# A change to a kernel

A Trainium2 kernel in Tile. Each change is traced through the code before it is run; then its result is given, and at the end why.

## The inputs

From the reference program:

~~~python
D_MODEL = 1024
BATCH = 1
SEQ = 512
DEPTH = 1
CHUNK = 64
D_MIX = D_MODEL
D_LRU = D_MIX // 2
D_SGU = D_MIX - D_LRU
LRU_HEADS = 8
LRU_HEAD_DIM = D_LRU // LRU_HEADS
CONV_WIDTH = 4
LRU_C = 8.0
SGU_HEADS = 8
SGU_HEAD_DIM = D_SGU // SGU_HEADS
SGU_BLOCK = 128
N_GROUPS = 4
EXPERTS_PER_GROUP = 8
N_EXPERTS = N_GROUPS * EXPERTS_PER_GROUP
TOP_K = 2
D_EXPERT = D_MODEL // 2
MOE_BLOCK = 512
EPS = 1e-6
kernel_name = "hybrid_rglru_gmlp_hmoe_block"
_drawn_inputs = setup_inputs
def setup_inputs(seed: int = 0) -> dict:
    key = jax.random.key(seed)
    ks = jax.random.split(key, 32)
    f32 = jnp.float32
    L = DEPTH
    nrm = lambda k, shape, scale: jax.random.normal(k, shape, f32) * scale
    gain = lambda k, shape: 1.0 + 0.01 * jax.random.normal(k, shape, f32)
    base = jax.random.uniform(ks[10], (L, D_LRU), f32, 0.9, 0.999) ** (1.0 / LRU_C)
    lru_lambda = jnp.log(base) - jnp.log1p(-base)
    return {
        "x": nrm(ks[0], (BATCH, SEQ, D_MODEL), 1.0),
        "c": nrm(ks[1], (BATCH, D_MODEL), 1.0),
        "ada_w": nrm(ks[2], (L, D_MODEL, 6 * D_MODEL), D_MODEL ** -0.5),
        "ada_b": nrm(ks[3], (L, 6 * D_MODEL), 0.01),
        "norm1_g": gain(ks[4], (L, D_MODEL)),
        "w_in": nrm(ks[5], (L, D_MODEL, 2 * D_MIX), D_MODEL ** -0.5),
        "conv_w": nrm(ks[6], (L, CONV_WIDTH, D_LRU), CONV_WIDTH ** -0.5),
        "conv_b": nrm(ks[7], (L, D_LRU), 0.01),
        "gate_a_w": nrm(ks[8], (L, LRU_HEADS, LRU_HEAD_DIM, LRU_HEAD_DIM), LRU_HEAD_DIM ** -0.5),
        "gate_a_b": nrm(ks[9], (L, D_LRU), 0.01),
        "gate_i_w": nrm(ks[11], (L, LRU_HEADS, LRU_HEAD_DIM, LRU_HEAD_DIM), LRU_HEAD_DIM ** -0.5),
        "gate_i_b": nrm(ks[12], (L, D_LRU), 0.01),
        "lru_lambda": lru_lambda,
        "sgu_ln_g": gain(ks[13], (L, D_SGU)),
        "sgu_ln_b": nrm(ks[14], (L, D_SGU), 0.01),
        "sgu_w": nrm(ks[15], (L, SGU_HEADS, SGU_BLOCK, SGU_BLOCK), SGU_BLOCK ** -0.5),
        "sgu_b": gain(ks[16], (L, SGU_HEADS, SGU_BLOCK)),
        "w_out": nrm(ks[17], (L, D_MIX, D_MODEL), D_MIX ** -0.5),
        "norm2_g": gain(ks[18], (L, D_MODEL)),
        "router_group_w": nrm(ks[19], (L, D_MODEL, N_GROUPS), D_MODEL ** -0.5),
        "router_group_b": nrm(ks[20], (L, N_GROUPS), 0.01),
        "router_expert_w": nrm(ks[21], (L, D_MODEL, N_EXPERTS), D_MODEL ** -0.5),
        "router_expert_b": nrm(ks[22], (L, N_EXPERTS), 0.01),
        "expert_w1": nrm(ks[23], (L, N_EXPERTS, D_MODEL, D_EXPERT), D_MODEL ** -0.5),
        "expert_w3": nrm(ks[24], (L, N_EXPERTS, D_MODEL, D_EXPERT), D_MODEL ** -0.5),
        "expert_w2": nrm(ks[25], (L, N_EXPERTS, D_EXPERT, D_MODEL), D_EXPERT ** -0.5),
        "final_g": gain(ks[26], (D_MODEL,)),
    }
def setup_inputs(seed=0):
    import zlib
    import numpy as np
    out = dict(_drawn_inputs(seed))
    spreads = {}
    factors = {'norm1_g': 12.86,
     'conv_b': 28.624,
     'gate_a_b': 64.0,
     'gate_i_b': 195.792,
     'sgu_ln_g': 200.0,
     'sgu_ln_b': 200.0,
     'sgu_b': 64.0,
     'norm2_g': 35.219,
     'router_group_b': 29.417,
     'router_expert_b': 118.173,
     'final_g': 164.374}
    for name, (base, spread) in spreads.items():
        noise = np.random.default_rng([zlib.crc32(name.encode()), seed]).standard_normal(out[name].shape)
        drawn = base * np.exp(spread * noise) if base else spread * noise
        out[name] = __import__('jax').numpy.asarray(drawn.astype(out[name].dtype))
    for name, factor in factors.items():
        out[name] = (out[name] * factor).astype(out[name].dtype)
    return out
~~~

## The kernel

This version passes the check below. Parts that the changes do not touch are left out, as marked.

~~~python
import numpy as np
import concourse.bass as bass
import concourse.tile as tile
from concourse import mybir
from concourse._compat import with_exitstack
from contextlib import ExitStack
F32 = mybir.dt.float32
F32R = mybir.dt.float32r
BF = mybir.dt.bfloat16
I32 = mybir.dt.int32
AF = mybir.ActivationFunctionType
OP = mybir.AluOpType
AX = mybir.AxisListType
P = 128
S, D, KD = 512, 1024, 8
NT = S // P
E, F, FC = 32, 512, 4
SLOT = 64
NP = E // 2
OVER_AT = 7
FB, FA = 4, 3
NOVER = S * 2 // (SLOT + 1)
WP, WQ = 5, 2
WARM = 18
EPS = 1e-6
@with_exitstack
def trunk(ctx, tc, a, out):
    nc = tc.nc
    sync, act, pool, dve, pe = nc.sync, nc.scalar, nc.gpsimd, nc.vector, nc.tensor
    ctx.enter_context(tc.manual_schedule(engines={mybir.EngineType.SP}))
    const = ctx.enter_context(tc.tile_pool(name="const", bufs=1))
    wp = ctx.enter_context(tc.tile_pool(name="wp", bufs=WP))
    small = ctx.enter_context(tc.tile_pool(name="small", bufs=2))
    psum = ctx.enter_context(tc.tile_pool(name="psum", bufs=2, space=bass.MemoryType.PSUM))
    ft = ctx.enter_context(tc.tile_pool(name="ft", bufs=2))
    front = ctx.enter_context(ExitStack())
    fp = front.enter_context(tc.tile_pool(name="fp", bufs=1))
    mixer = ctx.enter_context(ExitStack())
    fa = mixer.enter_context(tc.tile_pool(name="fa", bufs=1, side="right"))
    ring = ["h", "y", "c"]
    turn = [0]
    def bank(tag=None, shape=(P, 512), dt=F32):
        if tag is None:
            tag = ring[turn[0] % 3]
            turn[0] += 1
        return psum.tile(list(shape), dt, name=tag)
    def wtile(shape):
        return wp.tile(list(shape), F32, name="w8")
    def w8r():
        return ft.tile([P, 2, 2, 512], F32R, name="w8r", bufs=4)
    def t4(shape):
        return ft.tile(list(shape), F32, name="w8r", bufs=4)
    def t2(shape):
        return ft.tile(list(shape), F32, name="t2", bufs=6)
    def l8(dt=F32):
        return const.tile([P, 4, S], dt, name="l8", bufs=5)
    def split(hi, lo, src):
        act.activation(hi, src, AF.Copy)
        dve.tensor_tensor(lo, src, hi.bitcast(F32), op=OP.subtract)
    def three(o, w, x, first, last):
        pe.matmul(o, w[0], x[0], start=first, stop=False)
        pe.matmul(o, w[1], x[0], start=False, stop=False)
        pe.matmul(o, w[0], x[1], start=False, stop=last)
    def rep(v, n):
        return v.rearrange("p (a o) -> p a o", o=1).to_broadcast([P, v.shape[1], n])
    off = {}
    rows = []
    def load_rows(q, tile_, items):
        n = 0
        for name, ap in items:
            ap = ap.rearrange("(k p) -> k p", p=P)
            k = ap.shape[0]
            q.dma_start(tile_[n:n + k], ap)
            off[name] = n
            n += k
        return n
    by_hand = ctx.enter_context(ExitStack())
    by_hand.enter_context(tc.manual_schedule())
    rows_a = fa.tile([P, P], F32, name="rows_a")
    rows_b = fa.tile([P, P], F32, name="rows_b")
    pool.memset(rows_a, 0.0)
    pool.memset(rows_b, 0.0)
    rows_c = fa.tile([KD, P], F32, name="rows_c")
    x2 = const.tile([P, NT, D], F32, name="x2")
# ... lines 85 to 89 left out
    jp = fa.tile([P, P], F32, name="jp")
    pool.iota(jp, pattern=[[1, P]], base=0, channel_multiplier=-1, allow_small_or_imprecise_dtypes=True)
    ident = const.tile([P, P], F32, name="ident")
    dve.tensor_scalar(ident, jp, 0.0, None, op0=OP.is_equal)
    identr = const.tile([P, P], F32R, name="identr")
    dve.tensor_copy(identr, ident)
    before = fp.tile([P, P], BF, name="before")
    dve.tensor_scalar(before, jp, 0.0, None, op0=OP.is_gt)
    ones = fp.tile([P, P], BF, name="ones")
    dve.memset(ones, 1.0)
    onesf = fa.tile([P, 64], F32, name="onesf")
    dve.memset(onesf, 1.0)
    pidx = fa.tile([P, P], F32, name="pidx")
    pool.iota(pidx, pattern=[[0, P]], base=0, channel_multiplier=1, allow_small_or_imprecise_dtypes=True)
    slot = const.tile([P, P], F32, name="slot")
    pool.iota(slot, pattern=[[1, P]], base=1, channel_multiplier=0, allow_small_or_imprecise_dtypes=True)
    eidx = fp.tile([P, 1, E], F32, name="eidx")
    pool.iota(eidx, pattern=[[0, 1], [1, E]], base=0, channel_multiplier=0, allow_small_or_imprecise_dtypes=True)
    gidx = fp.tile([P, 4, 8], F32, name="gidx")
    pool.iota(gidx, pattern=[[1, 4], [0, 8]], base=0, channel_multiplier=0, allow_small_or_imprecise_dtypes=True)
    half = const.tile([P, 4], F32, name="half")
    for c in range(4):
        dve.tensor_scalar(half[:, c:c + 1], pidx[:, :1], 64.0, None, op0=OP.is_ge if c % 2 else OP.is_lt)
    onesq = fp.tile([P, P], F32, name="onesq")
    dve.memset(onesq, 1.0)
    quad = fa.tile([P, P], F32, name="quad")
# ... lines 116 to 118 left out
    eps = const.tile([P, 1], F32, name="eps")
# ... lines 120 to 123 left out
    class Ada:
        def __init__(self, pieces):
            self.pieces, self.sum = pieces, quad
        def load(self):
            n = len(self.pieces)
            step = (self.pieces[1] - self.pieces[0]) if n > 1 else 0
            w = a["ada_w"][0]
            self.w = []
            for kk in range(2):
                t = wtile((P, 4, 512))
                for q in range(n):
                    f = 512 // n
                    sync.dma_start(t[:, :, q * f:(q + 1) * f],
                                   w.rearrange("(k p) f -> p k f", p=P)[:, 4 * kk:4 * kk + 4,
                                                                       self.pieces[q]:self.pieces[q] + f])
                self.w.append(t)
        def mm(self, kk=None):
            if kk != 1:
                self.ps = bank("m")
            for k in range(KD) if kk is None else range(4 * kk, 4 * kk + 4):
                j = k % 4
                pe.matmul(self.ps[32 * j:32 * j + 32], crep[:, k, :], self.w[k // 4][:, j, :],
                          start=(k < 4), stop=(k >= 4), tile_position=(0, 32 * j))
            if kk != 0:
                self.m = t2((P, 512))
                act.activation(self.m, self.ps, AF.Copy)
        def add(self, eng):
            self.m, self.sum = t2((P, 512)), onesq
            if eng is dve:
                for k in range(KD):
                    w = self.w[k // 4][:, k % 4, :]
                    if k == 0:
                        dve.tensor_scalar(self.m, w, cond[:, 0:1], None, op0=OP.mult)
                    else:
                        dve.scalar_tensor_tensor(self.m, w, cond[:, k:k + 1], self.m, op0=OP.mult, op1=OP.add)
            else:
                for k in range(KD):
                    w = self.w[k // 4][:, k % 4, :]
                    act.activation(w, w, AF.Copy, scale=cond[:, k:k + 1])
                a, b = self.w
                pool.tensor_tensor(a, a, b, op=OP.add)
                pool.tensor_tensor(a[:, 0:2], a[:, 0:2], a[:, 2:4], op=OP.add)
                pool.tensor_tensor(self.m, a[:, 0], a[:, 1], op=OP.add)
        def columns(self):
            ps = bank("m", (P, 4))
            for q in range(4):
                pe.matmul(ps[:, q:q + 1], self.m[:, q * P:(q + 1) * P], self.sum[:, 0:1], start=True, stop=True)
            return ps
        def row(self, t):
            ps = bank("m")
            pe.matmul(ps, self.sum, self.m, start=True, stop=True)
            dve.tensor_tensor(t, ps, t, op=OP.add)
    class Block:
        def __init__(self, src):
            self.src, self.raw, self.r = src, [], []
        def load(self, kk):
            raw = wtile((P, 4, 512))
            sync.dma_start(raw, self.src[:, 4 * kk:4 * kk + 4, :])
            self.raw.append(raw)
        def split(self, k):
            raw = self.raw[k // 4][:, k % 4]
            if k % 2 == 0:
                self.parts = w8r()
            hi, lo = self.parts[:, k % 2, 0], self.parts[:, k % 2, 1]
            act.activation(hi, raw, AF.Copy)
            self.r.append((hi, lo))
            return lambda: dve.tensor_tensor(lo, raw, hi.bitcast(F32), op=OP.subtract)
    unit = [Ada((256 * q, 1024 + 256 * q)) for q in range(4)]
    unit += [Ada((2048,)), Ada((2560,))]
# ... lines 193 to 204 left out
    def spread(t, ap):
        sync.dma_start(t, bass.AP(tensor=ap.tensor, offset=ap.offset, ap=[[0, P], [1, t.shape[1]]]))
    sbb = fa.tile([P, 4, P], F32, name="sbb")
    src = a["sgu_b"][0].rearrange("(c h) i -> h c i", h=2)
    for h in range(2):
        s = src[h]
        sync.dma_start(sbb[64 * h:64 * h + 64],
                       bass.AP(tensor=s.tensor, offset=s.offset, ap=[[0, 64]] + [list(q) for q in s.ap]))
    for kk in range(2):
        b_v.load(kk)
    unit[4].load()
    gw = []
    for name in ("gate_a_w", "gate_i_w"):
        t = fa.tile([P, 4, P], F32, name=name)
        pool.memset(t, 0.0)
        src = a[name][0].rearrange("(c h) d e -> h d c e", h=2)
        for h in range(2):
            sync.dma_start(t[64 * h:64 * h + 64, :, 64 * h:64 * h + 64], src[h])
        gw.append(t)
    g1b = fp.tile([P, D], F32, name="g1b")
    spread(g1b, a["ada_b"][0, 2048:3072])
# ... lines 226 to 233 left out
    wr = fp.tile([P, KD, 40], F32, name="wr")
# ... lines 235 to 237 left out
    rb = fp.tile([P, 40], F32, name="rb")
# ... lines 239 to 241 left out
    g2b = const.tile([P, D], F32, name="g2b")
# ... lines 243 to 250 left out
    def rstd_of(ms):
        n = ms.shape[1]
        v = small.tile([P, n], F32, name=f"rs_v{n}")
        r = small.tile([P, n], F32, name=f"rs_r{n}")
        t = small.tile([P, n], F32, name=f"rs_t{n}")
# ... lines 256 to 261 left out
        dve.tensor_tensor(r, r, t, op=OP.mult)
        return r
    cond = fp.tile([P, KD], F32, name="cond")
    act.activation(cond, ident[:, 0:KD], AF.Silu)
    pt = bank("m", (P, KD))
    pe.transpose(pt, rows_c, ident[0:KD, 0:KD])
    act.activation(cond, pt, AF.Silu)
    crep = fa.tile([P, KD, 32], F32, name="crep")
    dve.tensor_copy(crep, rep(cond, 32))
    warm = fa.tile([P, 1], F32, name="warm")
    act.activation(warm, ident[:, 0:1], AF.Sqrt)
    def keep_warm(n):
        pt = bank("m", (P, P))
        for i in range(n):
            pe.matmul(pt, ident, ident, start=True, stop=True)
    keep_warm(WARM)
    cols_a = const.tile([P, P], F32, name="cols_a")
    cols_b = fa.tile([P, P], F32, name="cols_b")
    def ca(name, k, n=1):
        return cols_a[:, off[name] + k:off[name] + k + n]
    def cb_(name, k):
        return cols_b[:, off[name] + k:off[name] + k + 1]
    ss = fp.tile([P, NT], F32, name="ss")
    hl = const.tile([P, KD, S], F32R, name="b16l")
    hh = const.tile([P, KD, S], F32R, name="b16h")
# ... lines 287 to 289 left out
    def norm1(t):
        if t == 0:
            dve.scalar_tensor_tensor(xns[t], x2[:, t, :], 1.0 / D, x2[:, t, :], op0=OP.mult, op1=OP.mult,
                                     accum_out=ss[:, t:t + 1])
        else:
            act.activation(xns[t], x2[:, t, :], AF.Square, scale=1.0 / 32.0, accum_out=ss[:, t:t + 1])
        dve.tensor_scalar(xns[t], x2[:, t, :], rstd_of(ss[:, t:t + 1]), None, op0=OP.mult)
    def turn1(t):
        for kk in range(2):
            pt = bank(shape=(P, 4, P))
            for q in range(4):
                pe.transpose(pt[:, q, :], xns[t][:, (4 * kk + q) * P:(4 * kk + q + 1) * P], ident)
            turns.append(pt)
    def turned1(t):
        act.activation(hT[0][:, :, t * P:(t + 1) * P], turns[2 * t], AF.Copy)
        dve.tensor_copy(hT[1][:, :, t * P:(t + 1) * P], turns[2 * t + 1])
    s1 = const.tile([P, 2, KD], F32, name="s1")
    s2c = const.tile([P, 2, KD], F32, name="s2c")
    def modulate(u, q, s, gain, bias):
        ps = u.columns()
        t = small.tile([P, 2], F32, name="modt")
        dve.scalar_tensor_tensor(t, ps[:, 2:4], 1.0, ca("ada", bias + 8 + 2 * q, 2), op0=OP.add, op1=OP.add)
        dve.tensor_tensor(s[:, 1, 2 * q:2 * q + 2], ps[:, 0:2], ca("ada", bias + 2 * q, 2), op=OP.add)
        dve.tensor_tensor(s[:, 0, 2 * q:2 * q + 2], t, ca(gain, 2 * q, 2), op=OP.mult)
    def normed(k):
        hs = [(j, hT[j // 4][:, j % 4, :], s1[:, 0, j:j + 1], s1[:, 1, j:j + 1]) for j in (k, k + 1)]
        for j, h, g, b in hs:
            act.activation(hh[:, j, :], h, AF.Identity, scale=g, bias=b)
        for j, h, g, b in hs:
            dve.tensor_scalar(h, h, g, b, op0=OP.mult, op1=OP.add)
            dve.tensor_tensor(hl[:, j, :], h, hh[:, j, :].bitcast(F32), op=OP.subtract)
# ... lines 321 to 323 left out
    def high_to(n):
        while done[0] < min(n, len(flat)):
            b, k = flat[done[0]]
            rest.append(b.split(k))
            done[0] += 1
    def low():
        while rest:
            rest.pop(0)()
    def split_to(n):
        while done[0] < min(n, len(flat)):
            high_to(done[0] + 1)
            low()
    def proj_step(b, k, ps, cs=range(4)):
        w, x = b.r[k], (hh[:, k, :], hl[:, k, :])
        for n, (i, j) in enumerate(((0, 0), (1, 0), (0, 1))):
            for c in cs:
                sl = slice(c * P, (c + 1) * P)
                lhs, rhs = (x[j][:, sl], w[i]) if b is b_v else (w[i][:, sl], x[j])
                pe.matmul(ps[c], lhs, rhs, start=(k == 0 and n == 0), stop=(k == KD - 1 and n == 2))
    def banks4():
        return [bank() for c in range(4)]
    norm1(0)
    turn1(0)
# ... lines 347 to 349 left out
    pt = bank("m", (P, P))
    pe.transpose(pt, rows_a, ident)
    dve.tensor_copy(cols_a, pt)
    turned1(0)
# ... lines 354 to 367 left out
    ps = banks4()
# ... lines 369 to 383 left out
    pt = bank("m", (P, P))
    pe.transpose(pt, rows_b, ident)
    dve.tensor_copy(cols_b, pt)
    sw = [t2((P, 4, P)) for i in range(2)]
    for i in range(2):
        act.dma_start(sw[i], a["sgu_w"][0].rearrange("h i j -> i h j")[:, 4 * i:4 * i + 4, :])
# ... lines 390 to 396 left out
    split_to(12)
    by_hand.close()
    xr = l8()
    for c in range(4):
        act.activation(xr[:, c, :], ps[c], AF.Copy)
    wT = fa.tile([P, 8, P], F32, name="wT")
    for hp in range(2):
        pt = bank("m", (P, 4, P))
        for q in range(4):
            pe.transpose(pt[:, q, :], sw[hp][:, q, :], ident)
        dve.tensor_copy(wT[:, 4 * hp:4 * hp + 4, :], pt)
    dve.memset(wT[64:P, :, 0:64], 0.0)
    lam = cols_b[:, off["lam"]:off["lam"] + 4]
    sp = fa.tile([P, 10, 4], F32, name="sp")
# ... lines 411 to 427 left out
    hb = fa.tile([P, 8], F32, name="hb")
    dve.tensor_scalar(hb, cols_b[:, off["gab"]:off["gab"] + 8], 0.5, None, op0=OP.mult)
    xc = l8()
    def conv(c):
        dve.tensor_scalar(xc[:, c, :], xr[:, c, :], cb_("cw", 12 + c), cb_("cb", c), op0=OP.mult, op1=OP.add)
        for s in range(1, 4):
            dve.scalar_tensor_tensor(xc[:, c, s:], xr[:, c, :S - s], cb_("cw", 4 * (3 - s) + c), xc[:, c, s:],
                                     op0=OP.mult, op1=OP.add)
# ... lines 436 to 461 left out
    for c in range(4):
        for i, t in enumerate((ra, ia)):
            ps = bank("m")
            pe.matmul(ps, gw[i][:, c, :], xc[:, c, :], start=True, stop=True)
            act.activation(t[:, c, :], ps, AF.Sigmoid, bias=cb_('gab' if i==0 else 'gib', c))
    mv = fa.tile([P, NT, 2], F32, name="mv")
    for t in range(NT):
        st = small.tile([P, 6], F32, name="bst")
# ... lines 470 to 476 left out
    def lru_a(c):
        q, al, xi = t2s[c], ra[:, c, :], ia[:, c, :]
        dve.scalar_tensor_tensor(q, al, 1.0, q, op0=OP.add, op1=OP.mult)
        pool.tensor_scalar(al, q, -1.0, 1.0, op0=OP.mult, op1=OP.add)
        dve.tensor_tensor(xi, xi, xc[:, c, :], op=OP.mult)
        dve.scalar_tensor_tensor(q, al, 1.0, q, op0=OP.add, op1=OP.mult)
        act.activation(q, q, AF.Sqrt)
    def lru_b(c):
        q, al, xi = t2s[c], ra[:, c, :], ia[:, c, :]
        dve.tensor_tensor(xi, xi, q, op=OP.mult)
        dve.tensor_tensor_scan(xi, al, xi, 0.0, op0=OP.mult, op1=OP.add)
    ps = banks4()
# ... lines 489 to 506 left out
    for c in range(4):
        g = t2((P, S))
        act.activation(g, ps[c], AF.Gelu_apprx_tanh)
        gs.append(g)
    for c in range(4):
        lru_b(c)
# ... lines 513 to 517 left out
    ps = banks4()
# ... lines 519 to 529 left out
    split_to(36)
    yy.append([l8(F32R), l8(F32R)])
    for c in range(4):
        g = t2((P, S))
        act.activation(g, ps[c], AF.Gelu_apprx_tanh)
        sT = bank("m", (P, NT, P))
        for t in range(NT):
            for h in range(2):
                hd = 2 * c + h
                pe.matmul(sT[64 * h:64 * h + 64, t, :], vn[:, t, hd * 64:hd * 64 + 64], wT[:, hd, :],
                          start=True, stop=True, tile_position=(0, 64 * h))
        sv = t2((P, NT, P))
        dve.scalar_tensor_tensor(sv, sT, cb_("lng", c),
                                 sbb[:, c, :].rearrange("p (o i) -> p o i", o=1).to_broadcast([P, NT, P]),
                                 op0=OP.mult, op1=OP.add)
        dve.tensor_tensor(g, g, sv.rearrange("p t i -> p (t i)"), op=OP.mult)
        split(yy[1][0][:, c, :], yy[1][1][:, c, :], g)
    mixer.close()
    wq = ctx.enter_context(tc.tile_pool(name="wq", bufs=WQ, side="right"))
    nh = const.tile([P, NT, D], F32R, name="b16h")
    nl = const.tile([P, NT, D], F32R, name="b16l")
    def out_step(hf, t, k, ps):
        y, sl = yy[k // 4], slice(t * P, (t + 1) * P)
        three(ps, (y[0][:, k % 4, sl], y[1][:, k % 4, sl]), b_o[hf].r[k], k == 0, k == KD - 1)
    def out_add(hf, t, ps):
        cs = slice(hf * 512, (hf + 1) * 512)
        mx = t2((P, 512))
        dve.tensor_tensor(mx, ps, g1b[:, cs], op=OP.mult)
        dve.tensor_tensor(x2[:, t, cs], x2[:, t, cs], mx, op=OP.add)
    ss2 = fp.tile([P, NT, 2], F32, name="ss2")
    xTs = [[None, None] for t in range(NT)]
    def turned(hf, t):
        cs = slice(hf * 512, (hf + 1) * 512)
        pt = bank("m", (P, 4, P))
        for q in range(4):
            k = 4 * hf + q
            pe.transpose(pt[:, q, :], x2[:, t, k * P:(k + 1) * P], ident)
        xTs[t][hf] = t2((P, 4, P))
        act.activation(nl[:, t, cs], x2[:, t, cs], AF.Square, scale=1.0 / 32.0, accum_out=ss2[:, t, hf:hf + 1])
        act.activation(xTs[t][hf], pt, AF.Copy)
    ps = banks4()
    for k in range(KD):
# ... lines 572 to 587 left out
    a2, sh2 = s2c[:, 0], s2c[:, 1]
    brep = [t2((P, 4, P)) for kk in range(2)]
    for kk in range(2):
        dve.tensor_copy(brep[kk], rep(sh2[:, 4 * kk:4 * kk + 4], P))
    def logit_bias():
        ps = bank("m", (P, 40))
        for k in range(KD):
            pe.matmul(ps, brep[k // 4][:, k % 4, :], wr[:, k, :], start=(k == 0), stop=(k == KD - 1))
        dve.tensor_tensor(rb, ps, rb, op=OP.add)
        for k in range(KD):
            pool.tensor_scalar(wr[:, k, :], wr[:, k, :], a2[:, k:k + 1], None, op0=OP.mult)
    lg = fp.tile([P, NT, 40], F32, name="lg")
    rs2 = [None] * NT
    chosen = fp.tile([P, NT, E], BF, name="chosen")
    ohs = fp.tile([P, NT, 2, E], F32, name="ohs")
    gtop = fp.tile([P, NT, 8], F32, name="gtop")
    etop = fp.tile([P, NT, 8], F32, name="etop")
    rank = const.tile([P, NT, E], F32, name="rank")
    g4b = const.tile([P, 2, NT, 4 * SLOT], F32R, name="l8", bufs=5)
    lps = [None] * NT
    def logits(t, hf):
        if hf == 0:
            lps[t] = bank("m", (P, 40))
        for k in range(4 * hf, 4 * hf + 4):
            pe.matmul(lps[t], xTs[t][hf][:, k % 4, :], wr[:, k, :], start=(k == 0), stop=(k == KD - 1))
        if hf == 0:
            return
        s2 = small.tile([P, 1], F32, name="s2")
        dve.tensor_tensor(s2, ss2[:, t, 0:1], ss2[:, t, 1:2], op=OP.add)
        r = rstd_of(s2)
        rs2[t] = r
        dve.scalar_tensor_tensor(lg[:, t, :], lps[t], r, rb, op0=OP.mult, op1=OP.add)
        act.activation(nh[:, t, :], x2[:, t, :], AF.Copy, scale=r)
    def route(t):
        gl, el = lg[:, t, 0:8], lg[:, t, 8:40]
        gi = small.tile([P, 8], mybir.dt.uint32, name="gi")
        ei = small.tile([P, 8], mybir.dt.uint32, name="ei")
        other = small.tile([P, 4, 8], F32, name="other")
# ... lines 626 to 634 left out
    def ranks(t):
        ps = bank("m", (P, E))
        for tt in range(t):
            pe.matmul(ps, ones, chosen[:, tt, :], start=(tt == 0), stop=False)
        pe.matmul(ps, before, chosen[:, t, :], start=(t == 0), stop=True)
        dve.scalar_tensor_tensor(rank[:, t, :], ps, 1.0, chosen[:, t, :], op0=OP.add, op1=OP.mult)
        onehot(g4b[:, 0, t:t + 1, :], rank[:, t:t + 1, 0:4], 4, SLOT)
    def parts(t):
        for hf in range(2):
            cs = slice(hf * 512, (hf + 1) * 512)
            dve.scalar_tensor_tensor(nl[:, t, cs], x2[:, t, cs], rs2[t], nh[:, t, cs].bitcast(F32), op0=OP.mult,
                                     op1=OP.subtract)
    def onehot(g, rk, ne, ns):
        n = g.shape[1]
        dve.tensor_tensor(g.rearrange("p t (e i) -> p t e i", e=ne),
                          slot[:, :ns].rearrange("p (a b i) -> p a b i", a=1, b=1).to_broadcast([P, n, ne, ns]),
                          rk.rearrange("p t (e o) -> p t e o", o=1).to_broadcast([P, n, ne, ns]), op=OP.is_equal)
        return g
    g4s = [g4b[:, q % 2] for q in range(E // 4)]
    def gather0(t, i=None):
        if i is None:
            gather0(t, 0)
            gather0(t, 1)
        else:
            src = (nh, nl)[i]
            for k in range(KD):
                pe.matmul(acc[k // 2][:, k % 2, :], src[:, t, k * P:(k + 1) * P], g4s[0][:, t, :],
                          start=(t == 0 and i == 0 and k % 2 == 0), stop=(t == NT - 1 and i == 1),
                          skip_group_check=True)
    def scale_shift(o, ps, k):
        if k % 2:
            dve.tensor_scalar(o, ps, a2[:, k:k + 1], sh2[:, k:k + 1], op0=OP.mult, op1=OP.add)
        else:
            act.activation(o, ps, AF.Identity, scale=a2[:, k:k + 1], bias=sh2[:, k:k + 1])
    turned(0, 0)
    logit_bias()
    by_hand = ExitStack()
    by_hand.enter_context(tc.manual_schedule())
    for t in range(NT):
        ps = bank("h")
        for k in range(KD):
            out_step(1, t, k, ps)
            if k == 1 and t > 0:
                turned(1, t - 1)
            if k == 2 and t > 1:
                ranks(t - 2)
                parts(t - 2)
            if k == 4 and t > 0:
                logits(t - 1, 0)
                logits(t - 1, 1)
                route(t - 1)
            if k == 7 and t == NT - 1:
                logits(t, 0)
            if k == 6 and t < NT - 1:
                turned(0, t + 1)
        out_add(1, t, ps)
    ranks(NT - 2)
    parts(NT - 2)
    acc = [bank(tag, (P, 2, 4 * SLOT)) for tag in ("c", "c", "y", "y")]
    gather0(0, 0)
    turned(1, NT - 1)
    gather0(0, 1)
    logits(NT - 1, 1)
    gather0(1)
    gather0(2)
    route(NT - 1)
    ranks(NT - 1)
    parts(NT - 1)
    gather0(NT - 1)
    xT4b = [const.tile([P, KD, 4 * SLOT], F32, name="l8", bufs=5) for q in range(2)]
    xT4s = [xT4b[q % 2] for q in range(E // 4)]
    for k in range(KD):
        scale_shift(xT4s[0][:, k, :], acc[k // 2][:, k % 2, :], k)
    unit[11].row(g2b[:, 512:1024])
    by_hand.close()
    gd = fp.tile([P, NT, 4], F32, name="gd")
    gsum = fp.tile([P, NT], F32, name="gsum")
    wt = fp.tile([P, 5, NT], F32, name="wt")
    dve.tensor_tensor(gd, lg[:, :, 0:4], gtop[:, :, 0:1].to_broadcast([P, NT, 4]), op=OP.subtract)
    act.activation(gd, gd, AF.Exp)
    dve.tensor_tensor(wt[:, 0], etop[:, :, 1], etop[:, :, 0], op=OP.subtract)
    act.activation(wt[:, 0], wt[:, 0], AF.Exp)
    dve.tensor_reduce(gsum, gd, axis=AX.X, op=OP.add)
    dve.tensor_scalar(wt[:, 1], wt[:, 0], 1.0, None, op0=OP.add)
    dve.tensor_tensor(wt[:, 1], wt[:, 1], gsum, op=OP.mult)
    dve.reciprocal(wt[:, 3], wt[:, 1])
    dve.tensor_tensor(wt[:, 4], wt[:, 3], wt[:, 0], op=OP.mult)
    for i in range(2):
        dve.tensor_tensor(ohs[:, :, i, :], ohs[:, :, i, :], rep(wt[:, 3 + i], E), op=OP.mult)
    dve.tensor_tensor(ohs[:, :, 0, :], ohs[:, :, 0, :], ohs[:, :, 1, :], op=OP.add)
    wtp = const.tile([P, NT, 2, E], F32R, name="wtp")
    act.activation(wtp[:, :, 0, :], ohs[:, :, 0, :], AF.Copy)
    dve.tensor_tensor(wtp[:, :, 1, :], ohs[:, :, 0, :], wtp[:, :, 0, :].bitcast(F32), op=OP.subtract)
    ps = bank("m", (P, E))
    for tt in range(NT):
        pe.matmul(ps, ones, chosen[:, tt, :], start=(tt == 0), stop=(tt == NT - 1))
    nb = t2((P, 3, E))
    count = nb[:, 2]
    dve.tensor_copy(count, ps)
    dve.tensor_scalar(nb[:, 0], count, SLOT + 0.5, None, op0=OP.is_ge)
    for j in range(1, (S - SLOT + P - 1) // P):
        dve.tensor_scalar(nb[:, 1], count, SLOT + j * P + 0.5, None, op0=OP.is_ge)
        dve.tensor_tensor(nb[:, 0], nb[:, 0], nb[:, 1], op=OP.add)
    dve.memset(nb[:, 1], 1.0)
    upto = const.tile([P, 2, E], F32, name="upto")
    dve.tensor_tensor_scan(upto[:, 1], nb[:, 1], nb[:, 0], 0.0, op0=OP.mult, op1=OP.add)
    dve.tensor_tensor(upto[:, 0], upto[:, 1], nb[:, 0], op=OP.subtract)
    n_over = const.tile([P, 1], I32, name="n_over")
    dve.tensor_copy(n_over, upto[:, 1, E - 1:E])
    over_le = t2((P, NOVER, E))
    dve.tensor_tensor(over_le, upto[:, 1:2, :].to_broadcast([P, NOVER, E]),
                      rep(slot[:, 0:NOVER], E), op=OP.is_lt)
    over_e = fp.tile([P, NOVER], F32, name="over_e")
    dve.tensor_reduce(over_e, over_le, axis=AX.X, op=OP.add)
    over_id = const.tile([P, NOVER], I32, name="over_id")
    dve.tensor_scalar(over_id, over_e, E - 1.0, None, op0=OP.min)
    def gather_units(g, xT, ks):
        n = g.shape[2]
        hold = {}
        def unit(k, part):
            if part == 0:
                if k % 2 == 0 or "ps" not in hold:
                    hold["ps"] = bank("m", (P, 2, n))
                hold[k] = hold["ps"][:, k % 2, :]
            for t in (0, 1) if part == 0 else (2, 3):
                for i, src in enumerate((nh, nl)):
                    pe.matmul(hold[k], src[:, t, k * P:(k + 1) * P], g[:, t, :],
                              start=(t == 0 and i == 0), stop=(t == NT - 1 and i == 1))
            if part == 1:
                scale_shift(xT[:, k, :], hold[k], k)
        return [(lambda k=k, part=part: unit(k, part)) for k in ks for part in range(2)]
    ex = None
    def combine_units(cT, yh, yl):
        def unit(t, hf):
            cs = slice(hf * 512, (hf + 1) * 512)
            ps = bank("c")
            pe.matmul(ps, cT[:, t, :], yh[:, cs], start=True, stop=False)
            pe.matmul(ps, cT[:, t, :], yl[:, cs], start=False, stop=True)
            dve.tensor_tensor(x2[:, t, cs], x2[:, t, cs], ps, op=OP.add)
        return [(lambda t=t, hf=hf: unit(t, hf)) for hf in range(2) for t in range(NT)]
    def transposed_onehot(g, cT):
        pt = bank("m", (P, NT, P), F32R)
        for t in range(NT):
            pe.transpose(pt[:, t, :], g[:, t, :], identr)
        act.activation(cT, pt.bitcast(F32), AF.Copy)
    def hidden_t(gt):
        pt = bank("m", (P, FC, P))
        for q in range(FC):
            pe.transpose(pt[:, q, :], gt[:, q * P:(q + 1) * P], ident)
        gT = ex.tile([P, FC, P], F32, name="gT")
        act.activation(gT, pt, AF.Copy)
        return gT
    def expert_out(mm, yh, yl):
        for hf in range(2):
            y = bank("y")
            cs = slice(hf * 512, (hf + 1) * 512)
            mm(y, hf)
            yf = t2((P, 512))
            dve.tensor_tensor(yf, y, g2b[:, cs], op=OP.mult)
            split(yh[:, cs], yl[:, cs], yf)
    yb = const.tile([P, 2, D], F32R, name="l8", bufs=5)
    front.close()
    ex = ctx.enter_context(tc.tile_pool(name="ex", bufs=2))
    nload = [0]
    def slot8(shape):
        turn = nload[0] % (WP + WQ + 5)
        nload[0] += 1
        if turn < WP:
            return wtile(shape)
        if turn < WP + WQ:
            return wq.tile(list(shape), F32, name="w8q")
        if turn < WP + WQ + 4:
            return t4(shape)
        return const.tile(list(shape), F32, name="l8", bufs=5)
    def weights(src, n, f):
        r = []
        for kk in range(src.shape[0] // (n * P)):
            t = slot8((P, n, f))
            sync.dma_start(t, src.rearrange("(k p) f -> p k f", p=P)[:, n * kk:n * kk + n, :])
            r += [t[:, q, :] for q in range(n)]
        return r
    def weights2(name, pr, cs=slice(0, F)):
        r = [[], []]
        src = a[name][0, 2 * pr:2 * pr + 2].rearrange("e (k p) f -> p e k f", p=P)
        for kk in range(src.shape[2] // 2):
            t = slot8((P, 2, 2, F))
            for j in range(2):
                sync.dma_start(t[:, j], src[:, j, 2 * kk:2 * kk + 2, cs])
                r[j] += [t[:, j, q, :] for q in range(2)]
        return r
    def pair(pr, early, before_y, after):
        w1 = weights2("expert_w1", pr)
        w3 = weights2("expert_w3", pr)
        w2 = [weights2("expert_w2", pr, slice(hf * F, (hf + 1) * F)) for hf in range(2)]
        sl = slice((pr % 2) * 2 * SLOT, (pr % 2 + 1) * 2 * SLOT)
        g, xT = g4s[pr // 2][:, :, sl], xT4s[pr // 2][:, :, sl]
        def up(w):
            h = bank("h")
            for k in range(KD):
                for j in range(2):
                    pe.matmul(h[64 * j:64 * j + 64], xT[:, k, 64 * j:64 * j + 64], w[j][k],
                              start=(k == 0), stop=(k == KD - 1), tile_position=(0, 64 * j))
            return h
        h1 = up(w1)
        s = t2((P, F))
        act.activation(s, h1, AF.Silu)
        ps = bank("m", (P, 2, 2))
        for t in range(NT):
            pe.matmul(ps, g[:, t, :], wtp[:, t, :, 2 * pr:2 * pr + 2], start=(t == 0), stop=(t == NT - 1))
        ws = small.tile([P, 5], F32, name="ws")
        dve.scalar_tensor_tensor(ws[:, 0:4], ps.rearrange("p a b -> p (a b)"), 1.0, half, op0=OP.mult, op1=OP.mult,
                                 accum_out=ws[:, 4:5])
        cT = ex.tile([P, NT, P], F32R, name="cT")
        transposed_onehot(g, cT)
        for u in early:
            u()
        h3 = up(w3)
        gt = t2((P, F))
        dve.scalar_tensor_tensor(gt, s, ws[:, 4:5], h3, op0=OP.mult, op1=OP.mult)
        for u in before_y:
            u()
        gT = hidden_t(gt)
        for u in after:
            u()
        yh, yl = yb[:, 0], yb[:, 1]
        def mm(y, hf):
            for q in range(FC):
                for j in range(2):
                    pe.matmul(y[64 * j:64 * j + 64], gT[:, q, 64 * j:64 * j + 64], w2[hf][j][q],
                              start=(q == 0), stop=(q == FC - 1), tile_position=(0, 64 * j))
        expert_out(mm, yh, yl)
        return combine_units(cT, yh, yl)
    spare = [x.rearrange("p (h k) s -> p h (k s)", h=2) for x in xT4b]
    over_i = const.tile([P, 1], F32, name="over_i")
    def over_block(number, i):
        me = small.tile([P, 2, E], F32, name="me")
        v = small.tile([P, 8], F32, name="ov")
        dve.tensor_scalar(me[:, 0], upto[:, 0], over_i, None, op0=OP.is_le)
        dve.scalar_tensor_tensor(me[:, 0], upto[:, 1], over_i, me[:, 0], op0=OP.is_gt, op1=OP.mult)
        e = nc.values_load(over_id[0:1, number], engines=[mybir.EngineType.SP], min_val=0, max_val=E - 1)
        w1, w3, w2 = [weights(a[name][0, bass.ds(e, 1)].rearrange("e d f -> (e d) f"), n, f)
                      for name, n, f in (("expert_w1", 4, F), ("expert_w3", 4, F), ("expert_w2", 2, D))]
        dve.scalar_tensor_tensor(me[:, 1], upto[:, 0], 1.0, me[:, 0], op0=OP.mult, op1=OP.mult,
                                 accum_out=v[:, 1:2])
        dve.tensor_tensor(v[:, 2:3], over_i, v[:, 1:2], op=OP.subtract)
        dve.tensor_scalar(v[:, 2:3], v[:, 2:3], float(P), float(SLOT), op0=OP.mult, op1=OP.add)
        dve.tensor_scalar(over_i, over_i, 1.0, None, op0=OP.add)
        for t in range(NT):
            dve.scalar_tensor_tensor(me[:, 1], rank[:, t, :], 1.0, me[:, 0], op0=OP.mult, op1=OP.mult,
                                     accum_out=v[:, 4 + t:5 + t])
        dve.tensor_scalar(v[:, 4:8], v[:, 4:8], v[:, 2:3], None, op0=OP.subtract)
        g = g4b[:, i, :, 0:P]
        onehot(g, rep(v[:, 4:8], 1), 1, P)
        ps = bank("m", (P, 2, E))
        for t in range(NT):
            pe.matmul(ps, g[:, t, :], wtp[:, t, :, :], start=(t == 0), stop=(t == NT - 1))
        ws = small.tile([P, 2, E], F32, name="wso")
        wc = small.tile([P, 1], F32, name="wco")
        dve.scalar_tensor_tensor(ws, ps, 1.0,
                                 me[:, 0].rearrange("p (o e) -> p o e", o=1).to_broadcast([P, 2, E]),
                                 op0=OP.mult, op1=OP.mult, accum_out=wc)
        cT = ex.tile([P, NT, P], F32R, name="cT")
        transposed_onehot(g, cT)
        xe = spare[i][:, 0]
        for hf in range(2):
            cs = slice(hf * 512, (hf + 1) * 512)
            ps = bank("c")
            for t in range(NT):
                pe.matmul(ps, g[:, t, :], nh[:, t, cs], start=(t == 0), stop=False)
                pe.matmul(ps, g[:, t, :], nl[:, t, cs], start=False, stop=(t == NT - 1))
            act.activation(xe[:, cs], ps, AF.Copy)
        xT = spare[i][:, 1].rearrange("p (k s) -> p k s", k=KD)
        for k in range(KD):
            pt = bank("m", (P, P))
            pe.transpose(pt, xe[:, k * P:(k + 1) * P], ident)
            scale_shift(xT[:, k, :], pt, k)
        hs = []
        for w in (w1, w3):
            h = bank("h")
            for k in range(KD):
                pe.matmul(h, xT[:, k, :], w[k], start=(k == 0), stop=(k == KD - 1))
            hs.append(h)
        s = t2((P, F))
        act.activation(s, hs[0], AF.Silu)
        gt = t2((P, F))
        dve.scalar_tensor_tensor(gt, s, wc, hs[1], op0=OP.mult, op1=OP.mult)
        gT = hidden_t(gt)
        yh, yl = yb[:, 0], yb[:, 1]
        def mm(y, hf):
            for q in range(FC):
                pe.matmul(y, gT[:, q, :], w2[q][:, hf * F:(hf + 1) * F], start=(q == 0), stop=(q == FC - 1))
        expert_out(mm, yh, yl)
        for u in combine_units(cT, yh, yl):
            u()
    comb = []
    by_hand = ExitStack()
    by_hand.enter_context(tc.manual_schedule(engines={mybir.EngineType.PE}))
    for pr in range(NP):
        q = pr // 2
        if q + 1 < E // 4:
            if pr % 2 == 0:
                onehot(g4s[q + 1], rank[:, :, 4 * q + 4:4 * q + 8], 4, SLOT)
            gath = gather_units(g4s[q + 1], xT4s[q + 1], range(4 * (pr % 2), 4 * (pr % 2) + 4))
        else:
            gath = []
        fill = []
        for i in range(8):
            fill += comb[i:i + 1] + gath[i:i + 1]
        n = max(0, len(fill) - FB - FA)
        comb = pair(pr, fill[:n], fill[n:n + FB], fill[n + FB:])
        if pr == OVER_AT:
            by_hand.close()
            for u in comb:
                u()
            comb = []
            n = nc.values_load(n_over[0:1, :], min_val=0, max_val=NOVER)
            dve.memset(over_i, 0.0)
            with tc.If(n > 0):
                over_block(slice(0, 1), (pr // 2) % 2)
            n_more = n
            by_hand.enter_context(tc.manual_schedule(engines={mybir.EngineType.PE}))
    by_hand.close()
    for u in comb:
        u()
    dve.memset(over_i, 1.0)
    nload[0] = 0
    with tc.For_i(1, n_more, 1) as i:
        over_block(bass.ds(i, 1), 0)
    fg = spare[1][:, 0]
    ap = a["final_g"]
    act.dma_start(fg, bass.AP(tensor=ap.tensor, offset=ap.offset, ap=[[0, P], [1, D]]))
    fin = [spare[0][:, 0], spare[0][:, 1], spare[1][:, 1]]
    o = out[0].rearrange("(t p) d -> p t d", p=P)
    for t in range(NT):
        y = fin[t % 3]
        s2 = small.tile([P, 1], F32, name="s2")
        act.activation(y, x2[:, t, :], AF.Square, scale=1.0 / 32.0, accum_out=s2)
        r = rstd_of(s2)
        dve.scalar_tensor_tensor(y, x2[:, t, :], r, fg, op0=OP.mult, op1=OP.mult)
        sync.dma_start(o[:, t, :], y)
_INS = ["x", "c", "ada_w", "ada_b", "norm1_g", "w_in", "conv_w", "conv_b", "gate_a_w", "gate_a_b", "gate_i_w",
        "gate_i_b", "lru_lambda", "sgu_ln_g", "sgu_ln_b", "sgu_w", "sgu_b", "w_out", "norm2_g", "router_group_w",
        "router_group_b", "router_expert_w", "router_expert_b", "expert_w1", "expert_w3", "expert_w2", "final_g"]
def kernel(**inputs):
    import concourse.bacc as bacc
    from concourse.bass_utils import run_bass_kernel_spmd
    nc = bacc.Bacc("TRN2", target_bir_lowering=False, num_devices=1)
    arrays, aps = {}, {}
    for name in _INS:
        v = np.ascontiguousarray(inputs[name])
        arrays[f"in_{name}"] = v
        aps[name] = nc.dram_tensor(f"in_{name}", v.shape, mybir.dt.from_np(v.dtype), kind="ExternalInput").ap()
    out = nc.dram_tensor("out_0", (1, S, D), F32, kind="ExternalOutput").ap()
    with tile.TileContext(nc) as tc:
        trunk(tc, aps, out)
    r = run_bass_kernel_spmd(nc, [arrays], core_ids=[0])
    return r.results[0]["out_0"]
~~~

## The check

Each version is built for the chip and then run in the instruction-level simulator with its race detector on. The run must end, and the outputs must be finite and agree with the reference within bounds. A version can fail by a data race, a semaphore race, a deadlock, NaN or inf, wrong values, a read of memory that it has not written, or a refusal by the build. The simulator fills memory that was never written with NaN and refuses most reads of bytes that still belong to an earlier tile. Tile gives a tile its slot at its first write; tiles of one tag take their slots in the order in which the code first writes them, while other ready work may be reordered; a deadlock over slots is found when the kernel is built.

## Change 1, to the kernel above

~~~diff
--- before.py
+++ after.py
@@ -822,10 +822,12 @@
                 sync.dma_start(t[:, j], src[:, j, 2 * kk:2 * kk + 2, cs])
                 r[j] += [t[:, j, q, :] for q in range(2)]
         return r
-    def pair(pr, early, before_y, after):
+    def pair(pr, early, before_y, after, before_w2=None):
         w1 = weights2("expert_w1", pr)
         w3 = weights2("expert_w3", pr)
-        w2 = [weights2("expert_w2", pr, slice(hf * F, (hf + 1) * F)) for hf in range(2)]
+        def load2():
+            return [weights2("expert_w2", pr, slice(hf * F, (hf + 1) * F)) for hf in range(2)]
+        w2 = None if before_w2 else load2()
         sl = slice((pr % 2) * 2 * SLOT, (pr % 2 + 1) * 2 * SLOT)
         g, xT = g4s[pr // 2][:, :, sl], xT4s[pr // 2][:, :, sl]
         def up(w):
@@ -856,6 +858,9 @@
         gT = hidden_t(gt)
         for u in after:
             u()
+        if before_w2:
+            before_w2()
+            w2 = load2()
         yh, yl = yb[:, 0], yb[:, 1]
         def mm(y, hf):
             for q in range(FC):
@@ -866,14 +871,11 @@
         return combine_units(cT, yh, yl)
     spare = [x.rearrange("p (h k) s -> p h (k s)", h=2) for x in xT4b]
     over_i = const.tile([P, 1], F32, name="over_i")
-    def over_block(number, i):
+    def over_slots(i):
         me = small.tile([P, 2, E], F32, name="me")
         v = small.tile([P, 8], F32, name="ov")
         dve.tensor_scalar(me[:, 0], upto[:, 0], over_i, None, op0=OP.is_le)
         dve.scalar_tensor_tensor(me[:, 0], upto[:, 1], over_i, me[:, 0], op0=OP.is_gt, op1=OP.mult)
-        e = nc.values_load(over_id[0:1, number], engines=[mybir.EngineType.SP], min_val=0, max_val=E - 1)
-        w1, w3, w2 = [weights(a[name][0, bass.ds(e, 1)].rearrange("e d f -> (e d) f"), n, f)
-                      for name, n, f in (("expert_w1", 4, F), ("expert_w3", 4, F), ("expert_w2", 2, D))]
         dve.scalar_tensor_tensor(me[:, 1], upto[:, 0], 1.0, me[:, 0], op0=OP.mult, op1=OP.mult,
                                  accum_out=v[:, 1:2])
         dve.tensor_tensor(v[:, 2:3], over_i, v[:, 1:2], op=OP.subtract)
@@ -885,6 +887,8 @@
         dve.tensor_scalar(v[:, 4:8], v[:, 4:8], v[:, 2:3], None, op0=OP.subtract)
         g = g4b[:, i, :, 0:P]
         onehot(g, rep(v[:, 4:8], 1), 1, P)
+        return g, xT4b[i][:, :, 0:P], me
+    def over_gather(g, xT, me):
         ps = bank("m", (P, 2, E))
         for t in range(NT):
             pe.matmul(ps, g[:, t, :], wtp[:, t, :, :], start=(t == 0), stop=(t == NT - 1))
@@ -895,19 +899,26 @@
                                  op0=OP.mult, op1=OP.mult, accum_out=wc)
         cT = ex.tile([P, NT, P], F32R, name="cT")
         transposed_onehot(g, cT)
-        xe = spare[i][:, 0]
+        xe = []
         for hf in range(2):
             cs = slice(hf * 512, (hf + 1) * 512)
             ps = bank("c")
             for t in range(NT):
                 pe.matmul(ps, g[:, t, :], nh[:, t, cs], start=(t == 0), stop=False)
                 pe.matmul(ps, g[:, t, :], nl[:, t, cs], start=False, stop=(t == NT - 1))
-            act.activation(xe[:, cs], ps, AF.Copy)
-        xT = spare[i][:, 1].rearrange("p (k s) -> p k s", k=KD)
-        for k in range(KD):
-            pt = bank("m", (P, P))
-            pe.transpose(pt, xe[:, k * P:(k + 1) * P], ident)
-            scale_shift(xT[:, k, :], pt, k)
+            xe.append(t2((P, 512)))
+            act.activation(xe[hf], ps, AF.Copy)
+        for hf in range(2):
+            pt = bank("m", (P, 4, P))
+            for q in range(4):
+                pe.transpose(pt[:, q, :], xe[hf][:, q * P:(q + 1) * P], ident)
+            for q in range(4):
+                scale_shift(xT[:, 4 * hf + q, :], pt[:, q, :], 4 * hf + q)
+        return wc, cT
+    def over_block(number, xT, wc, cT):
+        e = nc.values_load(over_id[0:1, number], engines=[mybir.EngineType.SP], min_val=0, max_val=E - 1)
+        w1, w3, w2 = [weights(a[name][0, bass.ds(e, 1)].rearrange("e d f -> (e d) f"), n, f)
+                      for name, n, f in (("expert_w1", 4, F), ("expert_w3", 4, F), ("expert_w2", 2, D))]
         hs = []
         for w in (w1, w3):
             h = bank("h")
@@ -937,29 +948,28 @@
             gath = gather_units(g4s[q + 1], xT4s[q + 1], range(4 * (pr % 2), 4 * (pr % 2) + 4))
         else:
             gath = []
-        fill = []
-        for i in range(8):
-            fill += comb[i:i + 1] + gath[i:i + 1]
+        fill = comb + gath
         n = max(0, len(fill) - FB - FA)
-        comb = pair(pr, fill[:n], fill[n:n + FB], fill[n + FB:])
+        early, mid = fill[:n], None
         if pr == OVER_AT:
-            by_hand.close()
-            for u in comb:
-                u()
-            comb = []
-            n = nc.values_load(n_over[0:1, :], min_val=0, max_val=NOVER)
+            n_over_v = nc.values_load(n_over[0:1, :], min_val=0, max_val=NOVER)
             dve.memset(over_i, 0.0)
-            with tc.If(n > 0):
-                over_block(slice(0, 1), (pr // 2) % 2)
-            n_more = n
-            by_hand.enter_context(tc.manual_schedule(engines={mybir.EngineType.PE}))
+            over = over_slots(q % 2)
+            held = []
+            early.append(lambda: held.extend(over_gather(*over)))
+            def mid():
+                by_hand.close()
+                with tc.If(n_over_v > 0):
+                    over_block(slice(0, 1), over[1], *held)
+                by_hand.enter_context(tc.manual_schedule(engines={mybir.EngineType.PE}))
+        comb = pair(pr, early, fill[n:n + FB], fill[n + FB:], mid)
     by_hand.close()
     for u in comb:
         u()
-    dve.memset(over_i, 1.0)
     nload[0] = 0
-    with tc.For_i(1, n_more, 1) as i:
-        over_block(bass.ds(i, 1), 0)
+    with tc.For_i(1, n_over_v, 1) as i:
+        g, xT, me = over_slots(0)
+        over_block(bass.ds(i, 1), xT, *over_gather(g, xT, me))
     fg = spare[1][:, 0]
     ap = a["final_g"]
     act.dma_start(fg, bass.AP(tensor=ap.tensor, offset=ap.offset, ap=[[0, P], [1, D]]))
~~~

### Trace

1. The diff, in order.
- `pair`: new argument `before_w2`; with it the four `expert_w2` tiles are loaded after `after`, behind `before_w2()`. Touches `slot8` turns and the SP queue.
- `over_block` is split. `over_slots(i)` computes `me`, `v`, `over_i` and `g4b[:, i, :, 0:P]`, and returns `xT4b[i][:, :, 0:P]`.
- `over_gather` computes `wso`, `wco`, `cT`, two `t2` tiles for `xe`, two `m` banks of four transposes, and `xT`.
- `over_block(number, xT, wc, cT)` keeps the loads, the matmuls and the combine.
- Driver: `fill = comb + gath`; at pair 7 `over_slots` runs before the pair, `over_gather` ends `early`, and `mid` holds the `If`.
- Tail: `dve.memset(over_i, 1.0)` is gone; the loop calls all three parts.

2. Names. `mid` is None except at `pr == 7`, where `def mid()` binds it after `early, mid = fill[:n], None`. `held` is filled by `held.extend(over_gather(*over))` with `(wc, cT)`, and `over_gather(g, xT, me)` matches the triple returned. `mid` runs after `early`, so `*held` has two items. `n_over_v` is bound at pair 7 before the tail loop. No name is read early.

3. Is `over_i` right in the loop without the memset? It is set to 0.0 before `over_slots`, whose `dve.tensor_scalar(over_i, over_i, 1.0, ...)` now runs outside the `If`. It is 1.0 afterwards on both branches. Trip i=1 reads 1, trip i=2 reads 2. The removed line has been replaced by an unconditional increment.

4. Does the early one-hot overwrite columns still needed? At `pr = 7`, q = 3 and `q % 2` is 1, so it writes `g4b[:, 1, :, 0:128]`. Pair 7 has `sl` = 128:256. Columns 0:128 belonged to pair 6, whose `ws` matmuls and transposes were traced before; the gather from `g4s[3]` ran in pairs 4 and 5. The gather in pair 7 uses `g4s[4]`, index 0. The write is disjoint from the live columns and ordered behind the old readers.

5. The same for `xT`: `xT4b[1][:, :, 0:128]` was read by pair 6's two `up` calls. Pair 7 reads 128:256. `gath` of pair 7 writes `xT4b[0]`. Pair 8's gather into `xT4b[1]` comes after the `If` that reads it. A conservative dependency would only say: h1, then over writes, then h3, which agrees with PE order.

6. PSUM tag `m`, two slots. Pair 7: `comb` 8, `gath` 8, `len(fill)` 16, n = 9. `early` is eight combines, then unit (k=4, part 0), then `over_gather`. Unit (4,0) opens `hold["ps"]`, which stays live until (5,1). `over_gather` meanwhile opens four more `m` tiles: the weight product, the `cT` transposes, and two for `xe`. Would they need the held slot?
Slots come from a free pool, not by strict rotation. The front code confirms this: `lps[3]` is opened by `logits(t, 0)` at k == 7, then `ranks(NT - 2)` and `turned(1, NT - 1)` each open an `m` tile before `logits(NT - 1, 1)` finishes with it. So four successive tiles pass through the other slot, each freed by DVE or ACT without anything from the held one. No cycle.

7. Accumulation bits across that gap. The Trainium skill's PSUM page says a starting matmul clears bits over its own 2 KiB bank and written quadrants only. The held k=4 group sits in one bank and the over matmuls in others. Unit (5,0) starts in the same bank only after (4,1) stopped, and its clear leaves data. The sums survive.

8. `cT`, two slots in `ex`. Pair 7's takes the one left by pair 5. The over `cT` needs pair 6's, whose last readers are the eight combines. Under the old interleaving comb5 to comb7 came after `early`; with `comb + gath` all eight stand before the lambda on the manually ordered PE. Pair 8's `cT` is first written before pair 7's combines, but the over `cT` has been released after the `If`. This would have been a deadlock with the old order; `fill = comb + gath` closes it.

9. Other tags inside the pair. `gT`: pair 7's and the over block's, two slots. `t2`, six slots: `s`, `xe[0]`, `xe[1]`, then `gt`; later `s`, `gt`, `yf`. `h`: h1 and h3 are consumed before `mid`, freeing both. `c`: pair 6's combines are finished. `me`, `ov`, `wso`, `wco` have one live tile each. All fit.

10. Weight slots. A pair takes 4+4+4 = 12 turns, the over block 2+2+2 = 6. Pair 7: `w1` turns 0-3, `w3` 4-7; over 8, 9, 10, 11, 0, 1; `load2` 2, 3, 4, 5. Turns 0-3 reuse `w1` slots after h1, turns 4 and 5 `w3` slots after h3; both products precede `mid`. Pair 8 starts at turn 6, as with the old count of 18. In tag `l8`, `g4b`, two `xT4b` and `yb` take four slots, and turn 11 the fifth. SP order is `w1`, `w3`, over, `w2`, and none of the earlier work needs `w2`.

11. `yb` and `x2`. Pair 6's combines have read `yb` before `mid`. The over block writes `yb` and combines at once, then pair 7 writes it in `expert_out`, and its combines go to pair 8. Tracked accesses order these. The sum into `x2` only changes order.

12. Values when no expert overflows, since `over_gather` is now unconditional. `upto` is all 0, so `is_gt` gives `me` = 0, `v[:, 2]` = 64, `v[:, 4:8]` = -64; `slot` is 1..128, so `g` is zero. `xe` is zero, `xT` the shift, `wc` 0. All finite and unused. With overflow the arithmetic equals the old one; each `xe[hf]` holds columns of k = 4·hf+q, matching `scale_shift(..., 4 * hf + q)`.

13. Operands. Transposes are fp32, [128,128], four filling 2 KiB of one bank. ACT and DVE read slices of that bank alternately; Tile orders same-bank accesses. `xT[:, k, :]` is 128 adjacent elements. `values_load` for all engines now runs with PE manually ordered; SP already does such a load in that mode. `n_over` was written long before.

14. `wc` and `cT` are written outside the `If` and last read inside it. Their releases must hold on the untaken branch too; the printed lines show nothing against it. Manual mode is closed before the `If` and re-entered after, as formerly.

15. Weighing. No step reached a failure. The riskiest new access is the over `cT` in a two-slot tag during pair 7, closed by `fill = comb + gath` ahead of the appended lambda; next is the tile lifetime across the conditional. The forecast is that the version passes.

Verdict before the run: it passes the check (chance of passing: 82 in 100).

### Result

The version passed the check.

## Why change 1 passed

A near version deadlocked:

~~~text
DeadlockException: Deadlock detected!
Tile cT_3492 (needed by I-3498, InstActivation from kernel.py::779) is waiting for a slot of tag 'cT' (without tag= or offset=, a tile's tag is its name) of pool 'ex' (bufs=2); all of that tag's slots are held by cT_3230, cT_3438.
Tile m_3576 (needed by I-3577, InstMatmult from kernel.py::783) is waiting for a slot of tag 'm' (without tag= or offset=, a tile's tag is its name) of pool 'psum' (bufs=2); all of that tag's slots are held by m_3493, m_3558.
If the tiles on a line above must be live at the same time, raise bufs= for their tag or give some of them another tag.
  line 1000, in kernel: with tile.TileContext(nc) as tc:
~~~

From that version to this one:

~~~diff
--- before.py
+++ after.py
@@ -949,7 +949,5 @@
         else:
             gath = []
-        fill = []
-        for i in range(8):
-            fill += comb[i:i + 1] + gath[i:i + 1]
+        fill = comb + gath
         n = max(0, len(fill) - FB - FA)
         early, mid = fill[:n], None
~~~

The tightest place is tag `cT` of pool `ex`, with two slots. In pair 7, `over_gather` writes a third `cT` tile while pair 7's is still live, so it needs the slot of pair 6's. Pair 6's slot is freed only by its eight combines, and PE follows code order there. With `fill = comb + gath`, n = 9 puts all eight combines plus one gather unit into `early`, ahead of the appended lambda, so the slot is released first.

The near version's interleaving put only five combines in `early`; three came after `over_gather`, and the last stood in `fill[n + FB:]`, behind `hidden_t(gt)`. The message shows the result: cT_3492 waits on cT_3230 and cT_3438, likely pairs 6 and 7. m_3493, likely the one-hot transposes that I-3498 copies into cT_3492, cannot be freed. m_3558, likely the gather bank opened in `before_y`, is the other `m` slot, so m_3576, likely `hidden_t`'s tile, gets none. PE stops there, before the last combine that would release cT_3230.

In this version `hidden_t` meets no open gather bank, and the over tiles have drained, leaving a slot free. The rule, from the message and Tile's slot rules: in a manually ordered stream, a slot's last reader must not stand behind anything that waits for that slot.

On a chip. No chip run of this version is shown, and a pass in the simulator leaves that open.

The trace in hindsight. The forecast was right, and step 8 decided it: it counted the two `cT` slots, placed the eight combines before the lambda, and called the old order a deadlock, as the near run shows. Recounted: n = 16 - 7 = 9; the pair uses 12 turns and the over block 6, so pair 8 starts at turn 6; `v[:, 4:8]` is -64 without overflow. Step 6 checked `m` only at `over_gather` and did not follow it to `hidden_t`, where the near version's second wait arose; the slot is free there. The pass settles the doubts of steps 6 and 14: one `m` slot serves the over tiles in turn, and tiles written outside the `If` and read inside it are accepted. Step 14 rested on builder behaviour not printed.

To carry over. When work that allocates a tile is inserted into a manually ordered stream, count the live tiles of its tag at that point and, if they fill its slots, check that the last readers of one of them do not stand in that stream behind anything that waits for that slot.
